# A change to a kernel

A Trainium2 kernel in raw Bass. Each change is traced through the code before it is run; then its result is given, and at the end why.

## The inputs

From the reference program:

~~~python
D_MODEL = 1024
BATCH = 1
SEQ = 512
DEPTH = 1
DEC_BATCH = 8
DEC_SEQ = 1
PAST_LEN = 4096
PAGE_SIZE = 128
D_RNN = D_MODEL
RG_BLOCKS = 8
RG_BW = D_RNN // RG_BLOCKS
CONV_W = 4
RG_C = 8.0
M_HEADS = 4
M_DK = D_MODEL // M_HEADS
M_DV = D_MODEL // M_HEADS
D_M = M_HEADS * M_DV
MLSTM_CHUNK = 128
D_FF = ((8 * D_MODEL // 3) + 255) // 256 * 256
N_MOD = 9
N_IN = D_RNN + 2 * M_HEADS * M_DK + 2 * D_M + 2 * M_HEADS + 2 * D_MODEL
EPS = 1e-6
kernel_name = 'griffin_mlstm_macaron_adaln_step'
~~~

The reference program's inputs, by name, type and shape:

~~~text
x_prompt: float32 [1, 512, 1024]
x_sample: float32 [8, 1, 1024]
state_conv: float32 [1, 8, 3, 1024]
state_rg_h: float32 [1, 8, 1024]
state_C: float32 [1, 8, 4, 256, 256]
state_n: float32 [1, 8, 4, 256]
state_m: float32 [1, 8, 4]
c_prompt: float32 [1, 1024]
c_sample: float32 [8, 1024]
w_ada: float32 [1, 1024, 9216]
b_ada: float32 [1, 9216]
g_norm1: float32 [1, 1024]
w_ff1_in: float32 [1, 1024, 5632]
w_ff1_out: float32 [1, 2816, 1024]
g_norm2: float32 [1, 1024]
w_in: float32 [1, 1024, 7176]
conv_w: float32 [1, 4, 1024]
conv_b: float32 [1, 1024]
w_rg_a: float32 [1, 8, 128, 128]
b_rg_a: float32 [1, 1024]
w_rg_i: float32 [1, 8, 128, 128]
b_rg_i: float32 [1, 1024]
rg_lambda: float32 [1, 1024]
b_ig: float32 [1, 4]
b_fg: float32 [1, 4]
w_br_a: float32 [1, 1024, 1024]
w_br_b: float32 [1, 1024, 1024]
w_out: float32 [1, 1024, 1024]
g_norm3: float32 [1, 1024]
w_ff2_in: float32 [1, 1024, 5632]
w_ff2_out: float32 [1, 2816, 1024]
g_final: float32 [1024]
~~~

## The kernel

This version passes the check below. Parts that the changes do not touch are left out, as marked.

~~~python
from contextlib import ExitStack
import numpy as np
import concourse.bass as bass
from concourse import mybir
from concourse.alu_op_type import AluOpType as ALU
F32 = mybir.dt.float32
F32R = mybir.dt.float32r
ACT = mybir.ActivationFunctionType
P = 128
D = 1024
KT = D // P
NP_ = 512
NB = 8
T = NP_ + NB
HALF = T // 2
D_FF = 2816
FT = D_FF // P
HEADS = 4
DT = 2
HD = DT * P
CH = NP_ // P
CONV_W = 4
NMOD = 9
EPS = 1e-6
QSCALE = HD ** -0.5
NEG = -1e30
# ... lines 27 to 34 stand in the diff
MIX = [("gates", 0)]
for _p, _key in enumerate([("q", 0), ("q", 1), ("k", 0), ("k", 1)]):
# ... lines 37 to 40 left out
EARLY = 4
# ... lines 42 to 50 left out
_at = MIX.index(("gb", 0))
MIX[_at:_at] = [("o", DT * (HEADS - 2)), ("o", DT * (HEADS - 2) + 1)]
for _j in range(KT):
# ... lines 54 to 61 stand in the diff
C_END = C_FFO2 + 3 * KT
T_FFI1 = 0
T_FFO1 = T_FFI1 + 2 * FT
T_MIX = T_FFO1 + KT
T_FFI2 = T_MIX + NMIX
# ... lines 67 to 86 left out
for _h in range(HEADS):
    _groups = head_jobs(_h)
    if _h + 1 < HEADS:
        _places = [MIX.index((w, DT * (_h + 1) + i)) for w in "qkv" for i in range(2)]
    else:
        _places = [MIX.index(("o", DT * _h - 2)), MIX.index(("o", DT * _h - 1))]
        _places += [MIX.index(("gb", j)) for j in range(EARLY)]
# ... lines 94 to 102 stand in the diff
    for _key in AFTER[_i]:
        JOB[_key] = M_MIX + len(JOB)
M_NORM3 = M_MIX + len(JOB)
M_NORM4 = M_NORM3 + 2
S_XN1 = 0
S_HID1 = S_XN1 + 1 + KT
S_XN2 = S_HID1 + FT
S_HA = S_XN2 + 1 + KT
S_HB = S_HA + KT
# ... lines 112 to 117 stand in the diff
          gate_b, st_conv, st_h, st_C, st_n, st_m,
          yT, o_convp, o_convs, o_h, o_Cp, o_Cs, o_ns, o_m):
    ctx = ExitStack()
    with ctx:
        def sb(name, shape, dt=F32, stack=ctx):
            return stack.enter_context(nc.sbuf_tensor(name, shape, dt))
        def sem(name):
            return ctx.enter_context(nc.semaphore(name))
        x = sb("x", [P, KT, T])
        xn_h = sb("xn_h", [P, KT, T], F32R)
        xn_l = sb("xn_l", [P, KT, T], F32R)
# ... lines 129 to 138 stand in the diff
        gb_t = sb("gb_t", [P, 1])
        eps_t = sb("eps_t", [P, 1])
# ... lines 141 to 144 left out
        tb = [sb(f"tb{i}", [P, T]) for i in range(4)]
        ssq = sb("ssq", [P, T])
        rstd = ssq
# ... lines 148 to 164 stand in the diff
        hb_l = sb("hb_l", [P, KT, T], F32R, mix_stack)
        row_i = sb("row_i", [HEADS, T], F32, mix_stack)
        row_f = sb("row_f", [HEADS, T], F32, mix_stack)
        row_m = sb("row_m", [HEADS, T], F32, mix_stack)
        heads_stack = ExitStack()
        q_0 = sb("q_0", [P, DT, T], F32, heads_stack)
        k_0 = sb("k_0", [P, DT, T], F32, heads_stack)
        rg_stack = ExitStack()
        rg_u = [sb(f"rg_u{i}", [P, T], F32, rg_stack) for i in range(2)]
# ... lines 174 to 181 stand in the diff
        mg_h = sb("mg_h", [P, KT, T], F32R, mg_stack)
        mg_l = sb("mg_l", [P, KT, T], F32R, mg_stack)
        mg_stack.close()
# ... lines 185 to 198 left out
        heads_stack.close()
        mix_stack.close()
        n_cs, n_ho = KT * (CONV_W - 1) * NB, KT * (NB + 1)
        convs = ssq[:, 0:n_cs].rearrange("p (k j b) -> p k j b", k=KT, j=CONV_W - 1)
        hout = ssq[:, n_cs:n_cs + n_ho].rearrange("p (k n) -> p k n", k=KT)
# ... lines 204 to 210 stand in the diff
            return ap.rearrange("p (h n) -> p h n", h=2)
        def slot_view(t):
            return big[t % 2][:, :, 0:HALF]
        raw_in = [sem(f"raw_in{i}") for i in range(RING)]
        w_hi_ready = sem("w_hi_ready")
        w_lo_ready = sem("w_lo_ready")
        chunk_done = sem("chunk_done")
        evac = [sem(f"evac{i}") for i in range(2)]
        job_done = sem("job_done")
        taken = [sem(f"taken{i}") for i in range(BANKS)]
# ... lines 221 to 232 stand in the diff
        x_ready = sem("x_ready")
        std_ready = sem("std_ready")
# ... lines 235 to 237 left out
        rg_in = sem("rg_in")
# ... lines 239 to 262 left out
        dch = sem("dch")
        ach = sem("ach")
        block = ctx.enter_context(nc.Block())
        def wait_evac(eng, t):
            eng.wait_ge(evac[t % 2], t // 2 + 1)
        def wait_taken(eng, m):
# ... lines 269 to 309 stand in the diff
            pool.wait_ge(sel0, 3)
            nc.gpsimd.affine_select(out=ident[:, :], in_=ident[:, :], compare_op=ALU.not_equal, fill=1.0,
                                    base=0, pattern=[[-1, P]], channel_multiplier=1).then_inc(const_ready, 1)
            nc.gpsimd.affine_select(out=maskneg[:, :], in_=maskneg[:, :], compare_op=ALU.is_ge, fill=NEG,
                                    base=0, pattern=[[1, P]], channel_multiplier=-1).then_inc(const_ready, 1)
            nc.gpsimd.affine_select(out=sel[:, :, :], in_=sel[:, :, :], compare_op=ALU.not_equal, fill=1.0,
                                    base=0, pattern=[[-1, HEADS], [0, P]], channel_multiplier=1
# ... lines 317 to 330 stand in the diff
            pool.dma_start(sth[:, :, :], st_h).then_inc(rg_in, 16)
            def load_state(n):
                if n >= 4:
                    pool.wait_ge(c_out[n % 4], 16 * (n // 4))
                pool.dma_start(cst_c[:, n % 4, :, :], st_C[n].rearrange("p (d e) -> p d e", d=DT)
# ... lines 336 to 368 left out
        def _(pe):
            def product(c, c_expr, t, t_half, xh, xl, k0, n, first=True, last=True, ready=None):
                pe.wait_ge(w_lo_ready, c_expr + 1)
                if first and not (isinstance(t_half, int) and t_half == 0):
                    pe.wait_ge(evac[t % 2], t_half)
                out = big[t % 2]
                wh, wl = w_h[c % RING], w_l[c % RING]
                for i in range(n):
                    if ready is not None:
                        pe.wait_ge(lo_ready, ready(k0 + i))
                    w = slice(i * P, (i + 1) * P)
                    for s, (a, b) in enumerate(((wh, xh), (wh, xl), (wl, xh))):
                        for hf in range(2):
                            ins = nc.tensor.matmul(out[:, hf, 0:HALF], a[:, w],
                                                   b[:, k0 + i, hf * HALF:(hf + 1) * HALF],
                                                   start=first and i == 0 and s == 0,
                                                   stop=last and i == n - 1 and s == 2)
                ins.then_inc(chunk_done, 1)
            def job(m):
# ... lines 388 to 429 stand in the diff
                    for jj in range(2):
                        for k, (k0, n) in enumerate(FFO_CHUNKS):
# ... lines 432 to 444 stand in the diff
                m = JOB[key]
                out = job(m)
                h = a
                if kind in ("rga", "rgi"):
                    pe.wait_ge(rg_in, 16 * 7)
                    pe.wait_ge(conv_done, a + 1)
                    ins = nc.tensor.matmul(out[:, 0:HALF], wrg[:, 0 if kind == "rga" else 1, a, :],
                                           rg_u[a % 2][:, b * HALF:(b + 1) * HALF], start=True, stop=True)
                elif kind == "aT":
                    pe.wait_ge(rows_ready, 1)
                    for c in range(CH):
                        ins = nc.tensor.transpose(out[:, c * HEADS:(c + 1) * HEADS],
                                                  row_i[0:HEADS, c * P:(c + 1) * P], ident[0:HEADS, 0:HEADS])
                elif kind == "srow":
                    pe.wait_ge(row_exp, 1)
                    for hh in range(HEADS):
                        ins = nc.tensor.matmul(out[:, hh * 3 * NB:(hh + 1) * 3 * NB], sel[:, hh, :],
                                               rs[:, :, :].rearrange("h a b -> h (a b)"), start=True, stop=True)
                elif kind in ("kT", "vT"):
                    src = k_t[h % 2] if kind == "kT" else v_t
                    wait_evac(pe, T_OF[kind[0], DT * h + b])
                    for c in range(CH):
                        ins = nc.tensor.transpose(out[:, c * P:(c + 1) * P], src[:, b, c * P:(c + 1) * P],
                                                  ident[:, :])
                elif kind == "Bt":
                    ins = nc.tensor.matmul(out[:, 0:NP_], sel[:, h, :], row_f[:, 0:NP_], start=True, stop=True)
                elif kind == "em":
                    ins = nc.tensor.matmul(out[:, 0:NP_], sel[:, h, :], row_m[:, 0:NP_], start=True, stop=True)
                elif kind == "S":
                    for dt in range(DT):
                        ins = nc.tensor.matmul(out[:, b * P:NP_], k_t[h % 2][:, dt, b * P:(b + 1) * P],
                                               q_t[h % 2][:, dt, b * P:NP_], start=dt == 0, stop=dt == DT - 1)
                elif kind in ("den", "num"):
                    for c in range(CH):
# ... lines 479 to 482 left out
                        ins = nc.tensor.matmul(out[:, c * P:NP_], lhs, dmat[:, c, c * P:NP_],
                                               start=c == 0, stop=c == CH - 1)
                elif kind == "C":
                    pe.wait_ge(vw_ready, 5 * (h + 1))
                    for c in range(CH):
                        ins = nc.tensor.matmul(out[:, 0:HD + 1], ktok[:, c, b * P:(b + 1) * P], vtok[:, c, :],
                                               start=c == 0, stop=c == CH - 1)
                elif kind == "sm":
# ... lines 491 to 496 left out
                    for bb in range(4):
                        n = h * NB + 4 * b + bb
                        pe.wait_ge(c_in[n % 4], 16 * (n // 4 + 1))
                        for et in range(DT):
                            col = 2 * NB + et * 4 + bb
                            for dt in range(DT):
                                ins = nc.tensor.matmul(out[:, col:col + 1],
# ... lines 504 to 506 left out
                elif kind == "V":
                    pe.wait_ge(prod_ready, 2 * (h + 1))
                    for bb in range(2):
                        for et in range(DT):
                            v_col = sm[:, 2, et, 2 * b + bb:2 * b + bb + 1]
                            ins = nc.tensor.matmul(out[:, bb * HD + et * P:bb * HD + (et + 1) * P],
                                                   v_col.broadcast_to([P, P]), ident[:, :],
                                                   start=True, stop=True)
                ins.then_inc(job_done, 1)
            for i, (what, j) in enumerate(MIX):
                if what == "bra":
                    xh, xl, base = hb_h, hb_l, S_HA
                elif what == "brb":
                    xh, xl, base = hb_h, hb_l, S_HB
                elif what == "out":
                    xh, xl, base = mg_h, mg_l, S_MG
                else:
                    xh, xl, base = xn_h, xn_l, S_XN2 + 1
                t = T_MIX + i
                product(C_MIX + i, C_MIX + i, t, t // 2, xh, xl, 0, KT,
                        ready=(lambda kt: base + kt + 1) if i == 0 or (j == 0 and what in ("bra", "brb", "out"))
                        else None)
# ... lines 529 to 535 stand in the diff
            A = nc.scalar.activation
            own = [0]
            def link(ins):
                own[0] += 1
                ins.then_inc(ach, 1)
                act.wait_ge(ach, own[0])
            def split(c, c_expr, need, width=KT * P):
                act.wait_ge(raw_in[c % RING], need)
                if not isinstance(c_expr, int) or c_expr >= RING:
                    act.wait_ge(chunk_done, c_expr - (RING - 1))
                A(w_h[c % RING][:, 0:width], raw[:, c % RING, 0:width], ACT.Copy).then_inc(w_hi_ready, 1)
            def arrivals(c):
                return 16 * (c // RING + 1)
            def high(s, out, src):
                act.wait_ge(src_ready, sources(s) + 1)
                A(out, src, ACT.Copy).then_inc(hi_ready, 1)
            def squares(n, kt):
                if not isinstance(n, int) or n >= 1:
                    act.wait_ge(ssq_ready, n)
# ... lines 555 to 561 stand in the diff
                root(m)
                high(s_base, xn_h[:, :, NP_:T], ys[:, :, :])
                act.wait_ge(gain_ready, index + 1)
                for kt in range(KT):
                    act.wait_ge(nrm_ready, index * KT + kt + 1)
                    if kt >= 2:
                        act.wait_ge(lo_ready, s_base + kt)
# ... lines 569 to 596 stand in the diff
                            c = co + 3 * jj + k + LEAD
                            if isinstance(i, int) and i * 6 + c >= C_END:
                                continue
                            split(c, i * 6 + c, i * (16 * 6 // RING) + arrivals(c), FFO_CHUNKS[(k + LEAD) % 3][1] * P)
                        act.wait_ge(x_ready, i * 2 + (x_base + jj + 1))
                        squares(i * 2 + (sq_base + jj), i * 2 + jj)
# ... lines 603 to 624 stand in the diff
                for j in pair:
                    p = j % 2
                    for dst, kind, bias in ((rg_r, "rga", V_BA), (rg_i, "rgi", V_BI)):
                        for hf in range(2):
# ... lines 629 to 631 left out
                for j in pair:
# ... lines 633 to 635 left out
                    A(rg_a[p][:, :], rg_r[p][:, :], ACT.Exp, scale=c8[:, 0, j:j + 1]).then_inc(rg_ra, 1)
                    act.wait_ge(rg_ra, 2 * j + 1)
                    A(rg_r[p][:, :], rg_r[p][:, :], ACT.Tanh, scale=c8[:, 1, j:j + 1]).then_inc(rg_ra, 1)
                for j in pair:
                    act.wait_ge(rg_w, j + 1)
                    A(rg_v[j % 2][:, :], rg_v[j % 2][:, :], ACT.Sqrt).then_inc(rg_sq, 1)
            def small_job(key):
                kind, h, b = key
                m = JOB[key]
                src = bank[m % BANKS]
# ... lines 646 to 650 left out
                elif kind == "vT":
                    take(key, vtok[:, :, b * P:(b + 1) * P], src[:, :].rearrange("p (c f) -> p c f", c=CH), ACT.Copy)
                    if b == 1:
# ... lines 654 to 658 left out
                        for c in range(CH):
                            A(dmat[:, c, c * P:(c + 1) * P], tb[3][:, c * P:(c + 1) * P], ACT.Exp).then_inc(d_ready, 1)
                elif kind == "em":
                    if h:
                        act.wait_ge(cp_out, 16 * DT * h)
                    take(key, tb[1][:, 0:NP_], src[:, 0:NP_], ACT.Exp, scale=-1.0)
# ... lines 665 to 671 stand in the diff
                          scale=rsb[:, h, 1, 4 * b + bb:4 * b + bb + 1]).then_inc(c_scaled, 1)
            for i, (what, j) in enumerate(MIX):
                c = C_MIX + i + LEAD
                split(c, c, arrivals(c))
                t = T_MIX + i
                act.wait_ge(chunk_done, C_MIX + i + 1)
                src = slot_view(t)
                e = evac[t % 2]
                if what == "gates":
                    act.wait_ge(rg_in, 16 * 7)
                    A(two(row_i[:, :]), big[t % 2][0:HEADS, :, 0:HALF], ACT.Identity,
                      bias=gb_t[0:HEADS, :]).then_inc(ach, 1)
                    own[0] += 1
                    act.wait_ge(ach, own[0])
                    A(two(row_f[:, :]), big[t % 2][32:32 + HEADS, :, 0:HALF], ACT.Identity,
                      bias=gb_t[32:32 + HEADS, :]).then_inc(e, 1)
# ... lines 688 to 703 left out
                elif what in ("ga", "gb", "o"):
# ... lines 705 to 711 left out
                    A(two(tb[0 if what != "o" else 2][:, :]), src, ACT.Sigmoid).then_inc(e, 1)
# ... lines 713 to 721 left out
                if (what, j) == ("ga", 1):
                    act.wait_ge(f_abs, 1)
                    A(tb[3][0:HEADS, :], tb[3][0:HEADS, :], ACT.Exp, scale=-1.0).then_inc(f_exp, 1)
                elif (what, j) == ("ga", 2):
                    act.wait_ge(row_arg, 1)
                    A(rs[:, :, :], rs[:, :, :], ACT.Exp).then_inc(row_exp, 1)
                for key in AFTER[i]:
# ... lines 729 to 735 stand in the diff
            V = nc.vector
            own = [0]
            def link(ins):
                own[0] += 1
                ins.then_inc(dch, 1)
                dve.wait_ge(dch, own[0])
            def split(c, c_expr, width=KT * P):
                dve.wait_ge(w_hi_ready, c_expr + 1)
                V.tensor_tensor(w_l[c % RING][:, 0:width], raw[:, c % RING, 0:width],
                                w_h[c % RING][:, 0:width], ALU.subtract).then_inc(w_lo_ready, 1)
            def low(s, out, src, hi):
                dve.wait_ge(hi_ready, s + 1)
                V.tensor_tensor(out, src, hi, ALU.subtract).then_inc(lo_ready, 1)
            def add_squares(n, first):
                dve.wait_ge(sq_ready, n + 1)
                if first:
                    V.tensor_copy(ssq[:, :], tb[2][:, :]).then_inc(ssq_ready, 1)
# ... lines 753 to 764 stand in the diff
                        wait_taken(dve, m)
                V.scalar_tensor_tensor(gain[:, :, :], mod[:, scale * KT:(scale + 1) * KT, :], 1.0,
                                       vec[:, g, :].unsqueeze(2).broadcast_to([P, KT, NB + 1]),
                                       ALU.add, ALU.mult).then_inc(gain_ready, 1)
                dve.wait_ge(gain_ready, index + 1)
            def inverse_root(m):
                for hf in range(2):
                    wait_taken(dve, m + hf)
                    s = slice(hf * HALF, (hf + 1) * HALF)
                    link(V.reciprocal(rstd[:, s], rstd[:, s]))
            def norm(index, m, shift, s_base):
# ... lines 776 to 779 left out
                V.tensor_tensor(ys[:, :, :], ys[:, :, :], mod[:, shift * KT:(shift + 1) * KT, 1:],
                                ALU.add).then_inc(src_ready, 1)
# ... lines 782 to 793 left out
            def add_gated(t, kt, gate, ready_count):
                big_t = big[t % 2]
                V.scalar_tensor_tensor(x[:, kt, 0:HALF], big_t[:, 0, 0:HALF], mod[:, gate, 0:1],
                                       x[:, kt, 0:HALF], ALU.mult, ALU.add)
                V.scalar_tensor_tensor(x[:, kt, HALF:NP_], big_t[:, 1, 0:NP_ - HALF], mod[:, gate, 0:1],
                                       x[:, kt, HALF:NP_], ALU.mult, ALU.add)
                V.tensor_tensor(tmp8[:, :], big_t[:, 1, NP_ - HALF:HALF], mod[:, gate, 1:],
# ... lines 801 to 832 stand in the diff
                link(V.memset(ssq[:, :], 0.0))
                def turn(i):
                    for jj in range(2):
                        for k in range(3):
                            c = co + 3 * jj + k + LEAD
                            if isinstance(i, int) and i * 6 + c >= C_END:
                                continue
                            split(c, i * 6 + c, FFO_CHUNKS[(k + LEAD) % 3][1] * P)
                        dve.wait_ge(chunk_done, i * 6 + (co + 3 * jj + 3))
                        add_gated(to + jj, i * 2 + jj, i * 2 + (jj + gate), i + ((to + jj) // 2 + 1))
                        add_squares(i * 2 + (sq_base + jj), False)
                with dve.Fori(0, KT // 2 - 1) as i:
                    turn(i)
                turn(KT // 2 - 1)
            def log1p_times2z(z, z2, p):
                link(V.tensor_tensor(z2, z, z, ALU.mult))
                link(V.tensor_scalar(p, z2, 1.0 / 19, None, ALU.mult))
                for n in range(17, 1, -2):
# ... lines 851 to 866 stand in the diff
            V.scalar_tensor_tensor(sp[:, 0, :], lam, -1.0, lam, ALU.mult, ALU.max).then_inc(sp_abs, 1)
            for p in range(2):
                V.memset(rg_x[p][:, 0:CONV_W - 1], 0.0)
# ... lines 870 to 878 left out
            def conv(j):
# ... lines 880 to 882 left out
                if j == 0:
                    dve.wait_ge(rg_in, 16 * 7)
# ... lines 885 to 942 left out
            def sample_products(h):
# ... lines 944 to 957 left out
                V.tensor_tensor(stn[:, h, :, :], stn[:, h, :, :], kd[:, :, :], ALU.add).then_inc(states_ready, 1)
            def sample_outputs(h):
# ... lines 960 to 967 left out
                for et in range(DT):
# ... lines 969 to 971 left out
                    link(V.tensor_tensor(num, num, sv, ALU.add))
                    link(V.tensor_tensor(hm[:, et, NP_:T], num, den, ALU.mult))
            def small_job(key):
                kind, h, b = key
# ... lines 976 to 982 stand in the diff
                    V.tensor_copy(aT[:, :, :], src[:, 0:CH * HEADS].rearrange("p (c h) -> p c h", c=CH)
                                  ).then_inc(free, 1)
                elif kind == "srow":
                    done()
                    V.tensor_copy(rsb[:, :, :, :], src[:, 0:HEADS * 3 * NB].rearrange("p (h a b) -> p h a b", h=HEADS, a=3)
                                  ).then_inc(free, 1)
                elif kind == "Bt":
# ... lines 990 to 995 left out
                    V.tensor_copy(tb[0][:, 0:NP_], src[:, 0:NP_]).then_inc(free, 1)
# ... lines 997 to 1049 left out
            for i, (what, j) in enumerate(MIX):
# ... lines 1051 to 1062 left out
                elif what == "brb":
# ... lines 1064 to 1069 left out
                    gate = sgb[j] if j < EARLY else tb[0][:, :]
                    V.tensor_tensor(two(tb[1][:, :]), two(gate), slot_view(t), ALU.mult).then_inc(evac[t % 2], 1)
                    wait_evac(dve, t)
                    V.tensor_tensor(tb[1][:, :], tb[1][:, :], ma[:, j, :], ALU.add).then_inc(src_ready, 1)
                    low(S_MG + j, mg_l[:, j, :], tb[1][:, :], mg_h[:, j, :])
                elif what == "o":
                    wait_evac(dve, t)
                    V.tensor_tensor(hm[:, j % DT, :], hm[:, j % DT, :], tb[2][:, :], ALU.mult).then_inc(src_ready, 1)
                    low(S_HB + j, hb_l[:, j, :], hm[:, j % DT, :], hb_h[:, j, :])
                elif what == "out":
                    dve.wait_ge(chunk_done, C_MIX + i + 1)
# ... lines 1081 to 1086 left out
                for jj in RG_AT.get(i, ()):
                    rg_weight(jj)
# ... lines 1089 to 1095 stand in the diff
                    dve.wait_ge(y_out[kt % 2], 16 * (kt // 2))
                V.scalar_tensor_tensor(tb[2 + kt % 2][:, :], x[:, kt, :], vec[:, V_GF, kt:kt + 1], rstd[:, :],
# ... lines 1098 to 1135 left out
    gate_b = np.zeros((P, 1), f32)
    gate_b[0:HEADS, 0] = g["b_ig"][0]
    gate_b[32:32 + HEADS, 0] = g["b_fg"][0]
    vecs = np.stack([g["g_norm1"][0], g["g_norm2"][0], g["g_norm3"][0], g["g_final"], g["conv_b"][0],
                     g["b_rg_a"][0], g["b_rg_i"][0], g["rg_lambda"][0]])
# ... lines 1141 to 1143 left out
        "w_ada": _tiles(g["w_ada"][0]),
        "b_ada": np.ascontiguousarray(g["b_ada"][0].reshape(NMOD * KT, P).T),
        "ff1_in": up(g["w_ff1_in"][0]),
        "ff1_out": _tiles(g["w_ff1_out"][0]),
        "w_mix": w_mix,
        "ff2_in": up(g["w_ff2_in"][0]),
        "ff2_out": _tiles(g["w_ff2_out"][0]),
# ... lines 1151 to 1181 left out
    n_p = np.ascontiguousarray(cp[None, None, :, :, HD])
# ... lines 1183 to 1189 left out
~~~

## The check

Each version is built for the chip and then run in the instruction-level simulator with its race detector on. The run must end, and the outputs must be finite and agree with the reference within bounds. A version can fail by a data race, a semaphore race, a deadlock, NaN or inf, wrong values, a read of memory that it has not written, or a refusal by the build. The simulator fills memory that was never written with NaN and refuses most reads of bytes that still belong to an earlier tile.

## Change 1, to the kernel above

~~~diff
--- before.py
+++ after.py
@@ -27,8 +27,12 @@
 RING = 3
 LEAD = 2
 BANKS = 4
-ADA_FIRST = 16
-FFI_LOOPS, FFI_BODY = 7, 6
+ADA_FIRST = 2 * KT + 1
+UP1 = "PMPMPMPMM"
+UP2 = "PPPPPP"
+UP1_LOOPS, UP2_LOOPS = 2 * FT // 4, 2 * FT // 6
+SQ_FROM = 6
+MOD_JOBS = (0, 0, 1, 2, 3)
 FFO_CHUNKS = ((0, 8), (8, 8), (16, 6))
 (SH1, SC1, GA1, SH2, SC2, GA2, SH3, SC3, GA3) = range(NMOD)
 (V_G1, V_G2, V_G3, V_GF, V_CB, V_BA, V_BI, V_LAM, NVEC) = range(9)
@@ -54,8 +58,8 @@
     MIX += [("gb", _j)] * (_j >= EARLY) + [("brb", _j)]
 MIX += [("out", _j) for _j in range(KT)]
 NMIX = len(MIX)
-C_FFI1 = 0
-C_FFO1 = C_FFI1 + 2 * FT
+C_FFI1 = ADA_FIRST
+C_FFO1 = C_FFI1 + len(UP1) * UP1_LOOPS
 C_MIX = C_FFO1 + 3 * KT
 C_FFI2 = C_MIX + NMIX
 C_FFO2 = C_FFI2 + 2 * FT
@@ -94,9 +98,9 @@
     for _p, _g in zip(_places, _groups):
         AFTER[_p] += _g
 M_ADA0 = 0
-M_NORM1 = M_ADA0 + ADA_FIRST // 2
+M_NORM1 = M_ADA0 + (ADA_FIRST + 1) // 2
 M_ADA1 = M_NORM1 + 2
-M_NORM2 = M_ADA1 + FFI_LOOPS * 4
+M_NORM2 = M_ADA1 + UP1_LOOPS * BANKS
 M_MIX = M_NORM2 + 2
 JOB = {}
 for _i in range(-1, NMIX):
@@ -112,6 +116,8 @@
 S_MG = S_HB + KT
 S_XN3 = S_MG + KT
 S_HID2 = S_XN3 + 1 + KT
+def computed(m):
+    return m + 1 - (M_NORM1 - M_ADA0) - (M_NORM2 - M_ADA1) * (m >= M_NORM2)
 def sources(s):
     return s - FT * (s >= S_XN2) - FT * (s > S_HID2)
 def build(nc, xT, cT, w_ada, b_ada, ff1_in, ff1_out, w_mix, ff2_in, ff2_out, vecs, conv_w, w_rg,
@@ -129,10 +135,17 @@
         raw = sb("raw", [P, RING, KT * P])
         w_h = [sb(f"w_h{i}", [P, KT * P], F32R) for i in range(RING)]
         w_l = [sb(f"w_l{i}", [P, KT * P], F32R) for i in range(RING)]
-        ada = sb("ada", [P, 2, KT * P])
-        cs = sb("cs", [P, KT, NB + 1])
+        cst_c = sb("cst_c", [P, 4, DT, HD])
+        cs_stack = ExitStack()
+        cs = sb("cs", [P, KT, NB + 1], F32, cs_stack)
+        cs_hl = sb("cs_hl", [P, KT, 2 * (NB + 1)], F32R, cs_stack)
+        badat = sb("badat", [P, NMOD * KT], F32, cs_stack)
+        cs_stack.close()
+        stc = sb("stc", [P, KT, CONV_W - 1, NB])
+        sth = sb("sth", [P, KT, NB])
+        rs = sb("rs", [HEADS, 3, NB])
+        rsb = sb("rsb", [P, HEADS, 3, NB])
         mod = sb("mod", [P, NMOD * KT, NB + 1])
-        badat = sb("badat", [P, NMOD * KT])
         gain = sb("gain", [P, KT, NB + 1])
         vec = sb("vec", [P, NVEC, KT])
         cw = sb("cw", [P, KT, CONV_W])
@@ -148,17 +161,12 @@
         ys = sb("ys", [P, KT, NB])
         tmp8 = sb("tmp8", [P, NB])
         aT = sb("aT", [P, CH, HEADS])
-        rs = sb("rs", [HEADS, 3, NB])
-        rsb = sb("rsb", [P, HEADS, 3, NB])
         stn = sb("stn", [P, HEADS, DT, NB])
         stm = sb("stm", [HEADS, NB])
         hid_stack = ExitStack()
         hid_h = sb("hid_h", [P, FT, T], F32R, hid_stack)
         hid_l = sb("hid_l", [P, FT, T], F32R, hid_stack)
         hid_stack.close()
-        pre_stack = ExitStack()
-        ada_pre = sb("ada_pre", [P, ADA_FIRST, KT * P], F32, pre_stack)
-        pre_stack.close()
         mix_stack = ExitStack()
         ma = sb("ma", [P, KT, T], F32, mix_stack)
         hb_h = sb("hb_h", [P, KT, T], F32R, mix_stack)
@@ -174,8 +182,6 @@
         rg_x = [sb(f"rg_x{i}", [P, CONV_W - 1 + T], F32, rg_stack) for i in range(2)]
         rg_r, rg_i, rg_a, rg_v = ([sb(f"rg_{n}{i}", [P, T], F32, rg_stack) for i in range(2)] for n in "riav")
         wrg = sb("wrg", [P, 2, KT, P], F32, rg_stack)
-        stc = sb("stc", [P, KT, CONV_W - 1, NB], F32, rg_stack)
-        sth = sb("sth", [P, KT, NB], F32, rg_stack)
         c8 = sb("c8", [P, 2, KT], F32, rg_stack)
         rg_stack.close()
         mg_stack = ExitStack()
@@ -204,7 +210,6 @@
         convp = ssq[:, n_cs + n_ho:n_cs + n_ho + KT * (CONV_W - 1)].rearrange("p (k j) -> p k j", k=KT)
         sp = ssq[:, T - 4 * KT:T].rearrange("p (a k) -> p a k", a=4)
         cst = tb[1][:, 0:DT * (HD + 1)].rearrange("p (d e) -> p d e", d=DT)
-        cst_c = ada[:, :, :].rearrange("p a (b d e) -> p (a b) d e", b=2, d=DT)
         big = [ctx.enter_context(nc.psum_tensor(f"big{i}", [P, 2, 512], F32)) for i in range(2)]
         bank = [ctx.enter_context(nc.psum_tensor(f"bank{i}", [P, 512], F32)) for i in range(BANKS)]
         def two(ap):
@@ -221,12 +226,11 @@
         src_ready = sem("src_ready")
         hi_ready = sem("hi_ready")
         lo_ready = sem("lo_ready")
-        pre_in = [sem(f"pre_in{i}") for i in range(4)]
-        ada_in = [sem(f"ada_in{i}") for i in range(2)]
         const_ready = sem("const_ready")
         sel0 = sem("sel0")
         x_in = sem("x_in")
         small_in = sem("small_in")
+        cond_in = sem("cond_in")
         cs_ready = sem("cs_ready")
         sq_ready = sem("sq_ready")
         ssq_ready = sem("ssq_ready")
@@ -269,41 +273,39 @@
             eng.wait_ge(taken[m % BANKS], m // BANKS + 1)
         @block.sync
         def _(sp_):
-            sp_.dma_start(x[:, 0:KT // 2, :], xT[:, 0:KT // 2, :]).then_inc(x_in, 16)
-            sp_.dma_start(x[:, KT // 2:, :], xT[:, KT // 2:, :]).then_inc(x_in, 16)
-            for n in range(4):
-                tiles = slice(n * ADA_FIRST // 4, (n + 1) * ADA_FIRST // 4)
-                sp_.dma_start(ada_pre[:, tiles, :], w_ada[tiles].rearrange("t p f -> p t f")).then_inc(pre_in[n], 16)
             def load(c_static, c_expr, src, width=KT * P):
                 if not isinstance(c_expr, int) or c_expr >= RING:
                     sp_.wait_ge(w_lo_ready, c_expr - (RING - 1))
                 sp_.dma_start(raw[:, c_static % RING, 0:width], src).then_inc(raw_in[c_static % RING], 16)
-            def load_ffn(base, w_i, w_o):
-                for k in range(FFI_BODY):
-                    load(base + k, base + k, w_i[k])
-                with sp_.Fori(1, FFI_LOOPS) as i:
-                    for k in range(FFI_BODY):
-                        load(base + k, i * FFI_BODY + (base + k), w_i[i * FFI_BODY + k])
-                for k in range(FFI_LOOPS * FFI_BODY, 2 * FT):
-                    load(base + k, base + k, w_i[k])
-                base += 2 * FT
+            def load_ffn(base, pattern, loops, w_i, w_o):
+                n_p, n_m = pattern.count("P"), pattern.count("M")
+                with sp_.Fori(0, loops) as i:
+                    for k, kind in enumerate(pattern):
+                        before = pattern[:k].count(kind)
+                        src = w_i[i * n_p + before] if kind == "P" else w_ada[i * n_m + (ADA_FIRST + before)]
+                        load(base + k, i * len(pattern) + (base + k), src)
+                base += loops * len(pattern)
+                for n in range(loops * n_p, 2 * FT):
+                    load(base, base, w_i[n])
+                    base += 1
                 with sp_.Fori(0, KT) as i:
                     for k, (k0, n) in enumerate(FFO_CHUNKS):
                         load(base + k, i * 3 + (base + k), w_o[i, :, k0 * P:(k0 + n) * P], n * P)
-            load_ffn(C_FFI1, ff1_in, ff1_out)
+            sp_.dma_start(cs[:, :, :], cT).then_inc(cond_in, 16)
+            for c in range(ADA_FIRST):
+                if c == RING:
+                    sp_.dma_start(badat[:, :], b_ada).then_inc(small_in, 16)
+                    sp_.dma_start(vec[:, :, :], vecs).then_inc(small_in, 16)
+                load(c, c, w_ada[c])
+            load_ffn(C_FFI1, UP1, UP1_LOOPS, ff1_in, ff1_out)
             with sp_.Fori(0, NMIX // RING) as i:
                 for k in range(RING):
                     load(C_MIX + k, i * RING + (C_MIX + k), w_mix[i * RING + k])
             for k in range(NMIX // RING * RING, NMIX):
                 load(C_MIX + k, C_MIX + k, w_mix[k])
-            load_ffn(C_FFI2, ff2_in, ff2_out)
+            load_ffn(C_FFI2, UP2, UP2_LOOPS, ff2_in, ff2_out)
         @block.gpsimd
         def _(pool):
-            pool.dma_start(cs[:, :, :], cT).then_inc(small_in, 16)
-            pool.dma_start(badat[:, :], b_ada).then_inc(small_in, 16)
-            pool.dma_start(vec[:, :, :], vecs).then_inc(small_in, 16)
-            for t in range(2):
-                pool.dma_start(ada[:, t, :], w_ada[ADA_FIRST + t]).then_inc(ada_in[t], 16)
             nc.gpsimd.memset(ident[:, :], 0.0).then_inc(sel0, 1)
             nc.gpsimd.memset(maskneg[:, :], 0.0).then_inc(sel0, 1)
             nc.gpsimd.memset(sel[:, :, :], 0.0).then_inc(sel0, 1)
@@ -317,14 +319,6 @@
                                     ).then_inc(const_ready, 1)
             nc.gpsimd.memset(ones[:, :], 1.0).then_inc(const_ready, 1)
             nc.gpsimd.memset(eps_t[:, :], EPS).then_inc(const_ready, 1)
-            with pool.Fori(1, FFI_LOOPS * 4) as q:
-                pool.wait_ge(job_done, q + M_ADA1)
-                for t in range(2):
-                    pool.dma_start(ada[:, t, :], w_ada[q * 2 + (ADA_FIRST + t)]).then_inc(ada_in[t], 16)
-            pool.dma_start(cw[:, :, :], conv_w).then_inc(rg_in, 16)
-            pool.dma_start(gb_t[:, :], gate_b).then_inc(rg_in, 16)
-            pool.dma_start(stn[:, :, :, :], st_n).then_inc(rg_in, 16)
-            pool.dma_start(stm[:, :], st_m).then_inc(rg_in, 16)
             pool.wait_ge(chunk_done, C_MIX)
             pool.dma_start(wrg[:, :, :, :], w_rg).then_inc(rg_in, 16)
             pool.dma_start(stc[:, :, :, :], st_conv).then_inc(rg_in, 16)
@@ -388,42 +382,50 @@
                 if m >= BANKS:
                     pe.wait_ge(taken[m % BANKS], m // BANKS)
                 return bank[m % BANKS]
-            def modulation(out, weights, q16=None):
-                for t in range(2):
-                    if q16 is not None:
-                        pe.wait_ge(ada_in[t], q16)
-                    for kt in range(KT):
-                        ins = nc.tensor.matmul(out[:, t * (NB + 1):(t + 1) * (NB + 1)],
-                                               weights[:, t, kt * P:(kt + 1) * P], cs[:, kt, :],
-                                               start=kt == 0, stop=kt == KT - 1)
-                ins.then_inc(job_done, 1)
+            def modulation(c, c_expr, out):
+                pe.wait_ge(w_lo_ready, c_expr + 1)
+                for kt in range(KT):
+                    for s, w in enumerate((w_h[c % RING], w_l[c % RING])):
+                        ins = nc.tensor.matmul(out, w[:, kt * P:(kt + 1) * P], cs_hl[:, kt, :],
+                                               start=kt == 0 and s == 0, stop=kt == KT - 1 and s == 1)
+                ins.then_inc(chunk_done, 1)
+            def mod_columns(n):
+                return slice(n * 2 * (NB + 1), (n + 1) * 2 * (NB + 1))
             def norm_sums(m, ssq_count):
                 pe.wait_ge(ssq_ready, ssq_count)
                 for hf in range(2):
                     b = job(m + hf)
                     nc.tensor.matmul(b[:, 0:HALF], ones[:, :], ssq[:, hf * HALF:(hf + 1) * HALF],
                                      start=True, stop=True).then_inc(job_done, 1)
-            def ffn(cb, tbase, s_xn, s_hid, with_ada):
+            def ffn(cb, tbase, pattern, loops, s_xn, s_hid):
                 def xn_split(kt):
                     return s_xn + 2 + kt
+                n_p = pattern.count("P")
                 def turn(i):
-                    for k in range(FFI_BODY):
-                        product(cb + k, i * FFI_BODY + (cb + k), tbase + k,
-                                i * (FFI_BODY // 2) + (tbase + k) // 2, xn_h, xn_l, 0, KT,
-                                ready=xn_split if k == 0 else None)
-                        if with_ada and k in (0, 1, 3, 4):
-                            n = (0, 1, 3, 4).index(k)
-                            m = M_ADA1 + n
-                            pe.wait_ge(taken[m % BANKS], i + m // BANKS)
-                            modulation(bank[m % BANKS], ada, i * (4 * 16) + 16 * (n + 1))
-                first = 1 if cb == 0 else 0
+                    n = a = 0
+                    for k, kind in enumerate(pattern):
+                        c = cb + k
+                        if kind == "P":
+                            t = tbase + n
+                            product(c, i * len(pattern) + c, t, i * (n_p // 2) + t // 2, xn_h, xn_l, 0, KT,
+                                    ready=xn_split if k == 0 else None)
+                            n += 1
+                        else:
+                            m = M_ADA1 + MOD_JOBS[a]
+                            first = MOD_JOBS.index(MOD_JOBS[a])
+                            if a == first:
+                                pe.wait_ge(taken[m % BANKS], i + m // BANKS)
+                            modulation(c, i * len(pattern) + c, bank[m % BANKS][:, mod_columns(a - first)])
+                            a += 1
+                first = 1 if tbase == 0 else 0
                 if first:
                     turn(0)
-                with pe.Fori(first, FFI_LOOPS) as i:
+                with pe.Fori(first, loops) as i:
                     turn(i)
-                for k in range(FFI_LOOPS * FFI_BODY, 2 * FT):
-                    product(cb + k, cb + k, tbase + k, (tbase + k) // 2, xn_h, xn_l, 0, KT)
-                cb += 2 * FT
+                cb += loops * len(pattern)
+                for n in range(loops * n_p, 2 * FT):
+                    product(cb, cb, tbase + n, (tbase + n) // 2, xn_h, xn_l, 0, KT)
+                    cb += 1
                 tbase += 2 * FT
                 pe.wait_ge(lo_ready, s_hid + FT - 1)
                 with pe.Fori(0, KT // 2) as i:
@@ -432,13 +434,12 @@
                             product(cb + 3 * jj + k, i * 6 + (cb + 3 * jj + k), tbase + jj,
                                     i + (tbase + jj) // 2, hid_h, hid_l, k0, n, first=k == 0, last=k == 2,
                                     ready=(lambda kt: s_hid + FT) if k == 2 and jj == 0 else None)
+            pe.wait_ge(cs_ready, 3)
+            for c in range(ADA_FIRST):
+                modulation(c, c, job(M_ADA0 + c // 2)[:, mod_columns(c % 2)])
             pe.wait_ge(const_ready, 5)
-            pe.wait_ge(cs_ready, 1)
-            for q in range(ADA_FIRST // 2):
-                pe.wait_ge(pre_in[q // 2], 16)
-                modulation(job(M_ADA0 + q), ada_pre[:, 2 * q:2 * q + 2, :])
             norm_sums(M_NORM1, KT)
-            ffn(C_FFI1, T_FFI1, S_XN1, S_HID1, True)
+            ffn(C_FFI1, T_FFI1, UP1, UP1_LOOPS, S_XN1, S_HID1)
             norm_sums(M_NORM2, 2 * KT)
             def small_job(key):
                 kind, a, b = key
@@ -529,7 +530,7 @@
                 for key in AFTER[i]:
                     small_job(key)
             norm_sums(M_NORM3, 3 * KT)
-            ffn(C_FFI2, T_FFI2, S_XN3, S_HID2, False)
+            ffn(C_FFI2, T_FFI2, UP2, UP2_LOOPS, S_XN3, S_HID2)
             norm_sums(M_NORM4, 4 * KT)
         @block.scalar
         def _(act):
@@ -555,7 +556,7 @@
                 A(tb[2][:, :], x[:, kt, :], ACT.Square).then_inc(sq_ready, 1)
             def root(m):
                 for hf in range(2):
-                    act.wait_ge(job_done, m + hf + 1)
+                    act.wait_ge(job_done, computed(m + hf))
                     A(rstd[:, hf * HALF:(hf + 1) * HALF], bank[(m + hf) % BANKS][:, 0:HALF], ACT.Sqrt,
                       bias=eps_t[:, :], scale=1.0 / D).then_inc(taken[(m + hf) % BANKS], 1)
             def norm(index, m, shift, s_base):
@@ -569,28 +570,26 @@
                     A(tb[2 + kt % 2][:, 0:NP_], tb[kt % 2][:, 0:NP_], ACT.Identity,
                       bias=mod[:, shift * KT + kt, 0:1], scale=gain[:, kt, 0:1]).then_inc(src_ready, 1)
                     high(s_base + 1 + kt, xn_h[:, kt, 0:NP_], tb[2 + kt % 2][:, 0:NP_])
-            def ffn(cb, tbase, s_hid, sq_base, x_base):
-                def step(k, i, peeled):
-                    off = 0 if peeled else i * FFI_BODY
-                    third = 0 if peeled else i * (FFI_BODY // 2)
-                    c = cb + k + LEAD
-                    split(c, off + c, arrivals(c) + (0 if peeled else i * (16 * FFI_BODY // RING)))
-                    t = tbase + k
-                    if k % 2 == 0:
-                        act.wait_ge(chunk_done, off + (cb + k + 1))
+            def ffn(cb, tbase, pattern, loops, s_hid, sq_base, x_base):
+                n_p = pattern.count("P")
+                def step(c, t, i, kind):
+                    after = i * len(pattern)
+                    split(c + LEAD, after + (c + LEAD),
+                          i * (16 * len(pattern) // RING) + arrivals(c + LEAD))
+                    if kind == "P" and t % 2 == tbase % 2:
+                        act.wait_ge(chunk_done, after + (c + 1))
                         A(two(tb[0][:, :]), slot_view(t), ACT.Silu).then_inc(evac[t % 2], 1)
-                    else:
-                        act.wait_ge(evac[t % 2], third + (t // 2 + 1))
-                        A(hid_h[:, third + k // 2, :], tb[1][:, :], ACT.Copy).then_inc(hi_ready, 1)
-                first = 1 if cb == 0 else 0
-                for k in range(FFI_BODY * first):
-                    step(k, 0, True)
-                with act.Fori(first, FFI_LOOPS) as i:
-                    for k in range(FFI_BODY):
-                        step(k, i, False)
-                for k in range(FFI_LOOPS * FFI_BODY, 2 * FT):
-                    step(k, 0, True)
-                co = cb + 2 * FT
+                    elif kind == "P":
+                        act.wait_ge(evac[t % 2], i * (n_p // 2) + (t // 2 + 1))
+                        A(hid_h[:, i * (n_p // 2) + (t - tbase) // 2, :], tb[1][:, :], ACT.Copy).then_inc(hi_ready, 1)
+                with act.Fori(0, loops) as i:
+                    for k, kind in enumerate(pattern):
+                        step(cb + k, tbase + pattern[:k].count("P"), i, kind)
+                cb += loops * len(pattern)
+                for n in range(loops * n_p, 2 * FT):
+                    step(cb, tbase + n, 0, "P")
+                    cb += 1
+                co = cb
                 def turn(i):
                     for jj in range(2):
                         for k in range(3):
@@ -603,22 +602,28 @@
                 with act.Fori(0, KT // 2 - 1) as i:
                     turn(i)
                 turn(KT // 2 - 1)
-            act.wait_ge(small_in, 16 * 3)
+            for n in range(2):
+                tiles = slice(n * KT // 2, (n + 1) * KT // 2)
+                act.dma_start(x[:, tiles, :], xT[:, tiles, :]).then_inc(x_in, 16)
+            act.wait_ge(cond_in, 16)
             A(cs[:, :, :], cs[:, :, :], ACT.Silu).then_inc(cs_ready, 1)
-            act.wait_ge(x_in, 32)
-            for kt in range(KT):
-                squares(kt, kt)
-            for c in range(LEAD):
+            act.wait_ge(cs_ready, 1)
+            A(cs_hl[:, :, 0:NB + 1], cs[:, :, :], ACT.Copy).then_inc(cs_ready, 1)
+            for c in range(ADA_FIRST + LEAD):
                 split(c, c, arrivals(c))
+                if c >= SQ_FROM and c < SQ_FROM + KT:
+                    if c == SQ_FROM:
+                        act.wait_ge(x_in, 32)
+                    squares(c - SQ_FROM, c - SQ_FROM)
             act.wait_ge(const_ready, 5)
             norm(0, M_NORM1, SH1, S_XN1)
-            ffn(C_FFI1, T_FFI1, S_HID1, KT, 0)
+            ffn(C_FFI1, T_FFI1, UP1, UP1_LOOPS, S_HID1, KT, 0)
             norm(1, M_NORM2, SH2, S_XN2)
             act.wait_ge(sp_abs, 1)
             A(sp[:, 1, :], sp[:, 0, :], ACT.Exp, scale=-1.0).then_inc(exp_sp, 1)
             def take(key, out, in_, func, **kw):
                 m = JOB[key]
-                act.wait_ge(job_done, m + 1)
+                act.wait_ge(job_done, computed(m))
                 return A(out, in_, func, **kw).then_inc(taken[m % BANKS], 1)
             def rg_gates(pair):
                 act.wait_ge(lo_ready, S_HA + pair[0])
@@ -665,7 +670,7 @@
                 elif kind == "C":
                     take(key, cst[:, b, :], src[:, 0:HD + 1], ACT.Copy)
                 elif kind == "sm":
-                    act.wait_ge(job_done, m + 1)
+                    act.wait_ge(job_done, computed(m))
                     for bb in range(4):
                         n = h * NB + 4 * b + bb
                         A(cst_c[:, n % 4, :, :], cst_c[:, n % 4, :, :], ACT.Identity,
@@ -729,7 +734,7 @@
                     small_job(key)
             norm(2, M_NORM3, SH3, S_XN3)
             act.wait_ge(state_out, 16 * 5)
-            ffn(C_FFI2, T_FFI2, S_HID2, 3 * KT, 2 * KT)
+            ffn(C_FFI2, T_FFI2, UP2, UP2_LOOPS, S_HID2, 3 * KT, 2 * KT)
             root(M_NORM4)
         @block.vector
         def _(dve):
@@ -753,12 +758,13 @@
                 else:
                     dve.wait_ge(ssq_ready, n)
                     V.tensor_tensor(ssq[:, :], ssq[:, :], tb[2][:, :], ALU.add).then_inc(ssq_ready, 1)
-            def mod_tiles(m_static, m_expr, tile):
-                dve.wait_ge(job_done, m_expr + 1)
-                V.tensor_tensor(mod[:, bass.ds(tile, 2), :],
-                                bank[m_static % BANKS][:, 0:2 * (NB + 1)].rearrange("p (t n) -> p t n", t=2),
-                                badat[:, bass.ds(tile, 2)].unsqueeze(2).broadcast_to([P, 2, NB + 1]),
-                                ALU.add).then_inc(taken[m_static % BANKS], 1)
+            def mod_tiles(m, c_done, tile, n):
+                dve.wait_ge(chunk_done, c_done)
+                out = mod[:, bass.ds(tile, n), :]
+                src = bank[m % BANKS][:, 0:n * 2 * (NB + 1)].rearrange("p (t a n) -> p t a n", t=n, a=2)
+                link(V.tensor_tensor(out, src[:, :, 0, :],
+                                     badat[:, bass.ds(tile, n)].unsqueeze(2).broadcast_to([P, n, NB + 1]), ALU.add))
+                V.tensor_tensor(out, out, src[:, :, 1, :], ALU.add).then_inc(taken[m % BANKS], 1)
             def set_gain(index, scale, g, last_job):
                 if last_job is not None:
                     for m in range(last_job - BANKS, last_job):
@@ -801,32 +807,33 @@
                                 ALU.mult).then_inc(evac[t % 2], 1)
                 dve.wait_ge(evac[t % 2], ready_count)
                 V.tensor_tensor(x[:, kt, NP_:T], x[:, kt, NP_:T], tmp8[:, :], ALU.add).then_inc(x_ready, 1)
-            def ffn(cb, tbase, s_hid, gate, sq_base, with_ada):
-                def step(k, i, peeled):
-                    off = 0 if peeled else i * FFI_BODY
-                    third = 0 if peeled else i * (FFI_BODY // 2)
-                    c = cb + k + LEAD
-                    split(c, off + c)
-                    if k % 2:
-                        j = k // 2
-                        t = tbase + k
-                        dve.wait_ge(chunk_done, off + (cb + k + 1))
+            def ffn(cb, tbase, pattern, loops, s_hid, gate, sq_base):
+                n_p = pattern.count("P")
+                def step(c, t, i, kind, a):
+                    after, third = i * len(pattern), i * (n_p // 2)
+                    split(c + LEAD, after + (c + LEAD))
+                    if kind == "P" and t % 2 != tbase % 2:
+                        j = (t - tbase) // 2
+                        dve.wait_ge(chunk_done, after + (c + 1))
                         dve.wait_ge(evac[(t - 1) % 2], third + ((t - 1) // 2 + 1))
                         dve.wait_ge(lo_ready, third + (s_hid + j))
                         V.tensor_tensor(two(tb[1][:, :]), two(tb[0][:, :]), slot_view(t),
                                         ALU.mult).then_inc(evac[t % 2], 1)
                         low(third + (s_hid + j), hid_l[:, third + j, :], tb[1][:, :], hid_h[:, third + j, :])
-                    if with_ada and not peeled and k in (0, 1, 3, 4):
-                        n = (0, 1, 3, 4).index(k)
-                        mod_tiles(M_ADA1 + n, i * 4 + (M_ADA1 + n), i * 8 + (ADA_FIRST + 2 * n))
-                with dve.Fori(0, FFI_LOOPS) as i:
-                    for k in range(FFI_BODY):
-                        step(k, i, False)
-                for k in range(FFI_LOOPS * FFI_BODY, 2 * FT):
-                    step(k, 0, True)
-                co = cb + 2 * FT
+                    elif kind == "M" and MOD_JOBS[a] not in MOD_JOBS[a + 1:]:
+                        first = MOD_JOBS.index(MOD_JOBS[a])
+                        m = M_ADA1 + MOD_JOBS[a]
+                        mod_tiles(m, after + (c + 1), i * len(MOD_JOBS) + (ADA_FIRST + first), a + 1 - first)
+                with dve.Fori(0, loops) as i:
+                    for k, kind in enumerate(pattern):
+                        step(cb + k, tbase + pattern[:k].count("P"), i, kind, pattern[:k].count("M"))
+                cb += loops * len(pattern)
+                for n in range(loops * n_p, 2 * FT):
+                    step(cb, tbase + n, 0, "P", 0)
+                    cb += 1
+                co = cb
                 to = tbase + 2 * FT
-                if with_ada:
+                if tbase == T_FFI1:
                     for m in range(M_NORM2 - BANKS, M_NORM2):
                         wait_taken(dve, m)
                 link(V.tensor_scalar(mod[:, gate:gate + KT, :], mod[:, gate:gate + KT, :], 0.5, None, ALU.mult))
@@ -851,16 +858,22 @@
                     link(V.scalar_tensor_tensor(p, p, 1.0 / n, z2, ALU.add, ALU.mult))
                 link(V.scalar_tensor_tensor(p, p, 1.0, z, ALU.add, ALU.mult))
                 link(V.tensor_scalar(p, p, 2.0, None, ALU.mult))
-            for kt in range(KT):
-                add_squares(kt, kt == 0)
-            dve.wait_ge(small_in, 16 * 3)
-            for q in range(ADA_FIRST // 2):
-                mod_tiles(M_ADA0 + q, M_ADA0 + q, 2 * q)
-            for c in range(LEAD):
+            dve.wait_ge(cs_ready, 2)
+            V.tensor_tensor(cs_hl[:, :, NB + 1:], cs[:, :, :], cs_hl[:, :, 0:NB + 1],
+                            ALU.subtract).then_inc(cs_ready, 1)
+            for c in range(ADA_FIRST + LEAD):
                 split(c, c)
+                if c >= SQ_FROM and c < SQ_FROM + KT:
+                    add_squares(c - SQ_FROM, c == SQ_FROM)
+                done = c - LEAD + 1
+                if done > 0 and (done % 2 == 0 or done == ADA_FIRST):
+                    first = (done - 1) // 2 * 2
+                    if first == 0:
+                        dve.wait_ge(small_in, 16 * 2)
+                    mod_tiles(M_ADA0 + first // 2, done, first, done - first)
             set_gain(0, SC1, V_G1, M_NORM1)
             norm(0, M_NORM1, SH1, S_XN1)
-            ffn(C_FFI1, T_FFI1, S_HID1, GA1 * KT, KT, True)
+            ffn(C_FFI1, T_FFI1, UP1, UP1_LOOPS, S_HID1, GA1 * KT, KT)
             set_gain(1, SC2, V_G2, None)
             norm(1, M_NORM2, SH2, S_XN2)
             lam = vec[:, V_LAM, :]
@@ -976,7 +989,7 @@
                 m = JOB[key]
                 src = bank[m % BANKS]
                 def done():
-                    dve.wait_ge(job_done, m + 1)
+                    dve.wait_ge(job_done, computed(m))
                 free = taken[m % BANKS]
                 if kind == "aT":
                     done()
@@ -1089,7 +1102,7 @@
             set_gain(2, SC3, V_G3, None)
             norm(2, M_NORM3, SH3, S_XN3)
             dve.wait_ge(state_out, 16 * 5)
-            ffn(C_FFI2, T_FFI2, S_HID2, GA3 * KT, 3 * KT, False)
+            ffn(C_FFI2, T_FFI2, UP2, UP2_LOOPS, S_HID2, GA3 * KT, 3 * KT)
             inverse_root(M_NORM4)
             for kt in range(KT):
                 if kt >= 2:
~~~

### Trace

1. Hunks in order.
 - Constants: ADA_FIRST 16→17; patterns UP1 and UP2, MOD_JOBS, SQ_FROM; C_FFI1 becomes 17; M_NORM1, M_NORM2 and `computed` are redefined.
 - SBUF: `ada`, `ada_pre` go; `cst_c` becomes a tensor; `cs`, `cs_hl`, `badat` share bytes with `stc`, `sth`, `rs`, `rsb`.
 - Semaphores: `pre_in`, `ada_in` go, `cond_in` comes.
 - Sync queue: loads cs, badat, vec, and w_ada tiles through the `raw` ring.
 - Pool queue: loses the cs, badat, vec and ada loads, the refill loop, and the loads of `cw`, `gb_t`, `stn`, `stm`.
 - PE: `modulation` uses split weights and increments `chunk_done`; `ffn` takes a pattern.
 - ACT: issues the x loads, makes `cs_hl`, splits 19 chunks before norm 1.
 - DVE: low half of `cs_hl`, `mod_tiles` in two adds, and the patterned `ffn`.

2. Chunk totals. UP1 has 4 P and 5 M, with 44//4 = 11 loops: 44 products, 55 modulations. 17 + 55 = 72 = NMOD*KT, so every w_ada tile is loaded. C_FFO1 = 17 + 99 = 116, C_MIX = 140. The body of 9 is a multiple of RING, so `c % RING` stays static, and each slot gains 3 loads or 48 per trip, as `i * (16 * len(pattern) // RING)` says. UP2: 7 trips of 6, then n = 42, 43. The counts agree.

3. Does `job_done` still match its waits? `modulation` now increments only `chunk_done`. M_NORM1 = 9, M_ADA1 = 11, M_NORM2 = 55, M_MIX = 57. `computed(9)` = 1, `computed(10)` = 2, `computed(55)` = 56 - 9 - 44 = 3, `computed(57)` = 5. These count just the norm sums and later jobs. Closed.

4. PSUM banks. Trip 0: m = 11 is bank 3 and needs taken 2, from jobs 3 and 7; m = 12 is bank 0, needs 3, from 0, 4, 8; m = 13 and 14 need 3, from 1, 5, 9 and 2, 6, 10. Trip 5 adds 5 to each, trip 10 adds 10; each trip releases each bank once. MOD_JOBS puts two tiles in job 0, columns 0:18 and 18:36. Could the second group's start spoil the first? The Trainium skill's PSUM page says the first matmul flag clears bits, not data; group one has stopped, so its sums remain. DVE reads only after `mod_tiles` waits for the last chunk of the job, and the next writer waits `taken`. No same-bank overlap.

5. Prologue order. DVE at c = 3 handles done = 2 and frees bank 0; PE tile 8 needs that. ACT at chunk c waits `chunk_done` c-2, the sync load waits `w_lo_ready` c-2; for c = 18 that is 16 finished tiles, which need no later split. DVE at c = 18 has done = 17, first = 16, n = 1. `small_in` 32 comes from two loads issued at c = 3, which need `w_lo_ready` only afterwards. No cycle here. `cs_hl`: ACT writes the high half after `cs_ready` 1, DVE the low half after 2, PE waits 3. The operands are SBUF tensors and F32R weights, with 18 columns out.

6. The shared bytes. `cs` takes 288 B, `cs_hl` 576, `badat` 288; `stc` takes 768 and `sth` 256, so `stc` covers cs and part of cs_hl, and `sth` part of cs_hl and badat. The pool loads them after `pool.wait_ge(chunk_done, C_MIX)`. Is the last badat read ordered before that? DVE waits `wait_taken` for m = 51..54 before any `add_gated`, and PE's last down-projection product waits for an `evac` made by `add_gated`. Ordered.

7. Space. Resident small tensors go from 1056 B (cs, badat, rs, rsb) to 1504 B, while the rg region gives up 1024 B. The total cannot be formed, since allocation lines are left out; growth is at most 448 B where another region binds.

8. Removed pool loads. The fourteen-line hunk drops
`pool.dma_start(cw[:, :, :], conv_w).then_inc(rg_in, 16)`, and the same for `gb_t`, `stn`, `stm`. Are they added anywhere? The plus lines of the sync block issue cs, badat, vec, w_ada and the weight streams; the plus lines of ACT issue x only; the pool block gains nothing. No plus line names `conv_w`, `gate_b`, `st_n` or `st_m`.

9. What waits go with them? `rg_in` had seven increments of 16: cw, gb_t, stn, stm, wrg, stc, sth, total 112, exactly `16 * 7`. Now wrg, stc and sth remain: 48. The waits are untouched:
 - ACT, MIX item "gates" (i = 0): `act.wait_ge(rg_in, 16 * 7)`;
 - PE, rga/rgi jobs: `pe.wait_ge(rg_in, 16 * 7)`;
 - DVE, conv(0): `dve.wait_ge(rg_in, 16 * 7)`.
 Lines 336 to 368, part of the pool block, are left out, but unchanged; a further `rg_in` increment there would have put the old total above the 112 that the waits ask for, and the printed seven fill it.

10. Does the run get that far? By steps 2 to 6, the first FFN and norm 2 complete, `chunk_done` reaches 140, and the pool issues its three loads. ACT then does the split of chunk 142, waits for `chunk_done` 141, and stops at `rg_in` ≥ 112 with 48. It never evacuates "gates", so `evac[t % 2]` stays short and PE stops at a later mix product that needs that slot. Further ACT splits are missing too, so `w_hi_ready` stalls DVE, `w_lo_ready` stalls the sync loads. Nothing can raise `rg_in`.

11. Would the unwritten tensors be read first? ACT's gates activation reads `gb_t` behind the same wait, and `cw` is presumably read in conv behind DVE's wait, though those lines are partly left out. The stall comes before the printed reads.

12. Weighing: the missing 64 counts on `rg_in` are certain on every schedule and stop ACT at the first mix item. A missing-data read of `gb_t` or `cw` sits behind the wait. The SBUF total stays a small open doubt. The forecast is a hang in the mix phase.

Verdict before the run: it deadlocks (chance of passing: 3 in 100).

### Result

The version failed with a data race.

~~~text
RaceCondition: Single-core race (core 0)
READ(mod) without proper synchronization with prior op WRITE(mod) which is DVE instruction #97, but this READ is only synchronized with DVE instructions through #94.
Prior Instruction I-8948 : DVE TensorTensor out=[dt.float32@mod_set:R[DVE_tmp_8961][[648, 128], [1, 18]]] in=[dt.float32@bank3_set:[[512, 128], [18, 2], [1, 9]], dt.float32@badat_set:R[DVE_tmp_8955][[72, 128], [1, 2], [0, 9]]] op=AluOpType.add  update:S[dch]++1
Current Instruction I-8964 : DVE TensorTensor wait:S[dch]>=14 out=[dt.float32@mod_set:R[DVE_tmp_8961][[648, 128], [1, 18]]] in=[dt.float32@mod_set:R[DVE_tmp_8961][[648, 128], [1, 18]], dt.float32@bank3_set+9:[[512, 128], [18, 2], [1, 9]]] op=AluOpType.add  update:S[taken3]++1
~~~

## Trying a fix

The current instruction, I-8964, is the second add of `mod_tiles`. Its wait is `dch` >= 14, but it needs the write of `mod` by I-8948 (DVE #97), and the wait covers only through #94. `link` emits a fixed `own[0]`, computed once while `dve.Fori(0, loops)` repeats four `mod_tiles` calls: 11 trips add 44 to `dch`, and `own[0]` grows by 4. From the second trip the wait is already met; every later `link` is 40 short too. The `link(` added in `mod_tiles` set it off. A repair can use a count that follows `i`; a separate semaphore also keeps the later `link` counts exact. Steps 8 and 9 found a second fault: `rg_in` reaches 48, its waits ask 112. The four dropped loads must return.

~~~diff
--- before.py
+++ after.py
@@ -232,4 +232,5 @@
         small_in = sem("small_in")
         cond_in = sem("cond_in")
+        mod_part = sem("mod_part")
         cs_ready = sem("cs_ready")
         sq_ready = sem("sq_ready")
@@ -320,4 +321,8 @@
             nc.gpsimd.memset(ones[:, :], 1.0).then_inc(const_ready, 1)
             nc.gpsimd.memset(eps_t[:, :], EPS).then_inc(const_ready, 1)
+            pool.dma_start(cw[:, :, :], conv_w).then_inc(rg_in, 16)
+            pool.dma_start(gb_t[:, :], gate_b).then_inc(rg_in, 16)
+            pool.dma_start(stn[:, :, :, :], st_n).then_inc(rg_in, 16)
+            pool.dma_start(stm[:, :], st_m).then_inc(rg_in, 16)
             pool.wait_ge(chunk_done, C_MIX)
             pool.dma_start(wrg[:, :, :, :], w_rg).then_inc(rg_in, 16)
@@ -759,10 +764,12 @@
                     dve.wait_ge(ssq_ready, n)
                     V.tensor_tensor(ssq[:, :], ssq[:, :], tb[2][:, :], ALU.add).then_inc(ssq_ready, 1)
-            def mod_tiles(m, c_done, tile, n):
+            def mod_tiles(m, c_done, tile, n, count):
                 dve.wait_ge(chunk_done, c_done)
                 out = mod[:, bass.ds(tile, n), :]
                 src = bank[m % BANKS][:, 0:n * 2 * (NB + 1)].rearrange("p (t a n) -> p t a n", t=n, a=2)
-                link(V.tensor_tensor(out, src[:, :, 0, :],
-                                     badat[:, bass.ds(tile, n)].unsqueeze(2).broadcast_to([P, n, NB + 1]), ALU.add))
+                V.tensor_tensor(out, src[:, :, 0, :],
+                                badat[:, bass.ds(tile, n)].unsqueeze(2).broadcast_to([P, n, NB + 1]),
+                                ALU.add).then_inc(mod_part, 1)
+                dve.wait_ge(mod_part, count)
                 V.tensor_tensor(out, out, src[:, :, 1, :], ALU.add).then_inc(taken[m % BANKS], 1)
             def set_gain(index, scale, g, last_job):
@@ -824,5 +831,6 @@
                         first = MOD_JOBS.index(MOD_JOBS[a])
                         m = M_ADA1 + MOD_JOBS[a]
-                        mod_tiles(m, after + (c + 1), i * len(MOD_JOBS) + (ADA_FIRST + first), a + 1 - first)
+                        mod_tiles(m, after + (c + 1), i * len(MOD_JOBS) + (ADA_FIRST + first), a + 1 - first,
+                                  i * BANKS + (M_NORM1 - M_ADA0 + MOD_JOBS[a] + 1))
                 with dve.Fori(0, loops) as i:
                     for k, kind in enumerate(pattern):
@@ -871,5 +879,5 @@
                     if first == 0:
                         dve.wait_ge(small_in, 16 * 2)
-                    mod_tiles(M_ADA0 + first // 2, done, first, done - first)
+                    mod_tiles(M_ADA0 + first // 2, done, first, done - first, first // 2 + 1)
             set_gain(0, SC1, V_G1, M_NORM1)
             norm(0, M_NORM1, SH1, S_XN1)
~~~

The prologue counts `mod_part` 1 to 9; trip i waits for 4i + 10 to 4i + 13, ending at 53, so each second add follows its own first add. `dch` then counts only calls outside loops. The four loads bring `rg_in` back to 112 and write tensors with bytes of their own. New risks are one more register expression in the DVE loop and a hidden fault around the shared bytes or left-out lines. Both known faults are closed, so a pass is likely. Chance of passing: 84 in 100.

The patched version passed the check.

The pass confirms that the two cures together satisfy the check; the patched version was not run on a chip. `mod_part` follows the trip and adds no order beyond the one needed, so the race is cured. The patch gives up only the change's removal of four pool loads. That hunk was not tested alone, so the predicted hang was not seen in a run. The printed code shows no other `link` inside a `Fori` body. One sentence before the patch needs correcting: #94 is where the ordering from all the waits together ends, not what `dch` >= 14 covers. A trip of the DVE loop issues 21 DVE instructions, so the matching first add of the trip before, which raises `dch` to 14 on the first trip, comes 21 instructions before its next occurrence; the wait on `dch` reaches no further than that first-trip add.

## Why change 1 failed

The deciding rule comes from the code: a constant threshold on a rising semaphore orders only the first trip of a `Fori`. Before the change `mod_tiles` was one add released through `taken`, with no read of its own output and no `link`, so `mod_tiles` needed no wait on its own engine. A chip can be harmed: the Trainium skill's VectorE page measures stale same-engine reads between consecutive instructions without a semaphore.

The trace in hindsight. No step visited `link`. Step 1 noted "`mod_tiles` in two adds", step 4 followed only banks and `taken`, and step 10 then assumed that the first FFN completes. The pair `link(V.tensor_tensor(out, src[:, :, 0, :],` and `V.tensor_tensor(out, out, src[:, :, 1, :], ALU.add)` is a read after write on one engine. Reading `own[0] += 1` against `dve.Fori(0, loops)` would have shown the fault.

The later `link` on `mod[:, gate:gate + KT, :]` would have been too weak as well (not run).

Step 9's count stands: three `rg_in` loads give 48 against `16 * 7`. By that count the hang is a second fault, but it lies after the FFN and no run reached it unmended. The patched version does not have it, since it reissues the four loads on the pool queue.

Step 6 left out `rs` and `rsb`, which as declared also fall on `badat`. Step 12's ranking was wrong: the race came first.

To carry over. When a helper with a Python-side semaphore count is newly called inside a `Fori` body, check that its wait value contains the loop register; a constant threshold orders only the first trip, and later waits that use the same count fall behind too.
